# A change to a kernel

A Trainium2 kernel in Tile for eight cores. Each change is traced through the code before it is run; then its result is given, and at the end why.

## The inputs

From the reference program:

~~~python
D_MODEL = 1024
BATCH = 1
SEQ = 2048
DEPTH = 2
CHUNK = 64
HEAD_DIM = 64
ROPE_THETA = 10000.0
EPS = 1e-6
NEG_INF = -1e30
A_Q_HEADS = 8
A_KV_HEADS = 2
A_WINDOW = 128
A_WIN_CHUNKS = A_WINDOW // CHUNK
B_HEADS = 8
B_PREV_CHUNKS = 8
B_MAX_REL = 128
C_HEADS = 8
C_V_DIM = 2 * HEAD_DIM
Q_BLOCK = 128
A_Q = A_Q_HEADS * HEAD_DIM
A_KV = A_KV_HEADS * HEAD_DIM
A_W = A_Q
B_W = B_HEADS * HEAD_DIM
EVEN_IN = A_Q + 2 * A_KV + A_W + 4 * B_W
EVEN_MIX = A_W + B_W
C_QK = C_HEADS * 2 * HEAD_DIM
C_W = C_HEADS * C_V_DIM
ODD_IN = 2 * C_QK + 2 * C_W
N_EVEN = (DEPTH + 1) // 2
N_ODD = DEPTH // 2
EVEN_SIZES = (A_Q, A_KV, A_KV, A_W, B_W, B_W, B_W, B_W)
kernel_name = "chunk_causal_hybrid_swa_relbias_diffattn"
_drawn_inputs = setup_float32
def setup_float32(seed: int = 0) -> dict:
    key = jax.random.key(0)
    ks = jax.random.split(key, 24)
    f32 = jnp.float32
    def gain(k, shape):
        return jnp.ones(shape, f32) + 0.02 * jax.random.normal(k, shape, f32)
    return {
        "x": jax.random.normal(ks[0], (BATCH, SEQ, D_MODEL), f32),
        "ev_norm": gain(ks[1], (N_EVEN, D_MODEL)),
        "ev_w_in": jax.random.normal(ks[2], (N_EVEN, D_MODEL, EVEN_IN), f32) * D_MODEL ** -0.5,
        "ev_w_out": jax.random.normal(ks[3], (N_EVEN, EVEN_MIX, D_MODEL), f32) * EVEN_MIX ** -0.5,
        "ev_a_q_norm": gain(ks[4], (N_EVEN, HEAD_DIM)),
        "ev_a_k_norm": gain(ks[5], (N_EVEN, HEAD_DIM)),
        "ev_a_sinks": jax.random.normal(ks[6], (N_EVEN, A_Q_HEADS), f32),
        "ev_b_q_norm": gain(ks[7], (N_EVEN, HEAD_DIM)),
        "ev_b_k_norm": gain(ks[8], (N_EVEN, HEAD_DIM)),
        "ev_b_rel_bias": 0.5 * jax.random.normal(ks[9], (N_EVEN, B_HEADS, 2 * B_MAX_REL + 1), f32),
        "od_norm": gain(ks[10], (N_ODD, D_MODEL)),
        "od_w_in": jax.random.normal(ks[11], (N_ODD, D_MODEL, ODD_IN), f32) * D_MODEL ** -0.5,
        "od_w_out": jax.random.normal(ks[12], (N_ODD, C_W, D_MODEL), f32) * C_W ** -0.5,
        "od_q_norm": gain(ks[13], (N_ODD, HEAD_DIM)),
        "od_k_norm": gain(ks[14], (N_ODD, HEAD_DIM)),
        "od_lambda_q1": 0.1 * jax.random.normal(ks[15], (N_ODD, HEAD_DIM), f32),
        "od_lambda_k1": 0.1 * jax.random.normal(ks[16], (N_ODD, HEAD_DIM), f32),
        "od_lambda_q2": 0.1 * jax.random.normal(ks[17], (N_ODD, HEAD_DIM), f32),
        "od_lambda_k2": 0.1 * jax.random.normal(ks[18], (N_ODD, HEAD_DIM), f32),
        "od_subln": gain(ks[19], (N_ODD, C_V_DIM)),
    }
def setup_float32(seed=0):
    import zlib
    import numpy as np
    out = dict(_drawn_inputs(seed))
    spreads = {}
    factors = {'ev_norm': 8.0,
     'ev_a_q_norm': 8.0,
     'ev_a_k_norm': 8.0,
     'ev_a_sinks': 8.0,
     'ev_b_q_norm': 8.0,
     'ev_b_k_norm': 8.0,
     'ev_b_rel_bias': 2.875,
     'od_norm': 3.695,
     'od_q_norm': 7.012,
     'od_k_norm': 7.223,
     'od_lambda_q1': 2.692,
     'od_lambda_k1': 3.707,
     'od_lambda_q2': 2.876,
     'od_lambda_k2': 5.849,
     'od_subln': 8.0}
    for name, (base, spread) in spreads.items():
        noise = np.random.default_rng([zlib.crc32(name.encode()), seed]).standard_normal(out[name].shape)
        drawn = base * np.exp(spread * noise) if base else spread * noise
        out[name] = __import__('jax').numpy.asarray(drawn.astype(out[name].dtype))
    for name, factor in factors.items():
        out[name] = (out[name] * factor).astype(out[name].dtype)
    return out
def setup_inputs():
    return {k: jnp.asarray(v).astype(jnp.bfloat16) for k, v in setup_float32(0).items()}
~~~

## The kernel

This version passes the check below.

~~~python
import math
import numpy as np
import concourse.bass as bass
import concourse.tile as tile
from concourse import mybir
from concourse.masks import make_identity
F32 = mybir.dt.float32
F16 = mybir.dt.float16
BF16 = mybir.dt.bfloat16
ACT = mybir.ActivationFunctionType
ALU = mybir.AluOpType
AX = mybir.AxisListType
S, D, P, NT = 2048, 1024, 128, 16
EPS = 1e-6
BIG = 60000.0
GROUPS = [list(range(8))]
EVEN_OFF = dict(aq=0, ak=512, av=640, ag=768, bq=1280, bk=1792, bv=2304, bg=2816)
def input_shard_spec():
    eight = ("core_a", "core_b", "hbm")
    return {
        "ev_a_sinks": (None, eight),
        "ev_b_rel_bias": (None, eight, None),
    }
def _tables():
    inv = 1.0 / (10000.0 ** (np.arange(0, 64, 2, dtype=np.float32) / np.float32(64)))
    ang = np.arange(S, dtype=np.float32)[:, None] * inv[None, :].astype(np.float32)
    cos, sin = np.cos(ang).astype(np.float32), np.sin(ang).astype(np.float32)
    tok = lambda a: np.ascontiguousarray(a.reshape(NT, P, 32).transpose(1, 0, 2))
    ch = np.arange(S) // 64
    oh16 = (ch[None, :] % 16 == np.arange(16)[:, None]).astype(np.float32)
    oh32 = (ch[None, :] == np.arange(32)[:, None]).astype(np.float32)
    qa = np.zeros((16, S), np.float32)
    qb = np.zeros((32, S), np.float32)
    for t in range(NT):
        for cq in (2 * t, 2 * t + 1):
            cols = slice(cq * 64, cq * 64 + 64)
            okA = {(cq - j) % 16 for j in range(3)}
            okB = {(cq - j) % 16 for j in range(9)}
            for j in range(16):
                qa[j, cols] = 0.0 if j in okA else -BIG
                qb[j, cols] = 0.0 if j in okB else -BIG
            for c in range(2 * t - 8, 2 * t - 2):
                qb[16 + c % 16, cols] = 1.0
    qc = np.where(np.arange(32)[:, None] <= ch[None, :], 0.0, -BIG).astype(np.float32)
    auxA = np.stack([qa, oh16 * BIG], 1)
    auxB = np.stack([qb, np.concatenate([oh16 * BIG, oh16], 0)], 1)
    auxC = np.zeros((64, 2, S), np.float32)
    auxC[0, 1] = 1.0
    auxC[1:33] = np.stack([qc, oh32 * BIG], 1)
    return tok(cos), tok(sin), auxA.astype(np.float16), auxB.astype(np.float16), auxC.astype(np.float16)
def kernel(tc, ins, outs):
    nc = tc.nc
    out = outs[0]
    cos_np, sin_np, auxA_np, auxB_np, auxC_np = _tables()
    cos_d = nc.inline_tensor(cos_np, name="cos_tab")
    sin_d = nc.inline_tensor(sin_np, name="sin_tab")
    auxA_d = nc.inline_tensor(auxA_np, name="aux_a")
    auxB_d = nc.inline_tensor(auxB_np, name="aux_b")
    auxC_d = nc.inline_tensor(auxC_np, name="aux_c")
    lam_init = 0.8 - 0.6 * math.exp(-0.3)
    V, A, G, PE = nc.vector, nc.scalar, nc.gpsimd, nc.tensor
    pid = nc.partition_id()
    from contextlib import ExitStack
    with ExitStack() as es:
        es.enter_context(nc.allow_non_contiguous_dma(reason="small gathers"))
        es.enter_context(nc.allow_low_precision(reason="fp16 operands"))
        cst = es.enter_context(tc.tile_pool(name="cst", bufs=1))
        wk = es.enter_context(tc.tile_pool(name="wk", bufs=3))
        sm = es.enter_context(tc.tile_pool(name="sm", bufs=6))
        l1s = ExitStack()
        l1p = l1s.enter_context(tc.tile_pool(name="l1p", bufs=1))
        xo = cst.tile([P, 2, D], BF16, name="xo")
        mhalf = cst.tile([P, 4], F32, name="mhalf")
        V.memset(mhalf[:], -0.5)
        warm = cst.tile([P, 1], F32, name="warm")
        A.activation(warm[:], mhalf[:, 0:1], ACT.Exp)
        g1 = cst.tile([P, D], BF16, name="g1", tag="gd")
        nc.sync.dma_start(out=xo[:, 0, :], in_=ins["x"][0, bass.ds(pid * 128, 128), :])
        A.dma_start(out=g1[:], in_=ins["ev_norm"][0].partition_broadcast(P))
        nc.sync.dma_start(out=xo[:, 1, :], in_=ins["x"][0, bass.ds(pid * 128 + 1024, 128), :])
        def bload(ap1d, n, name, q=G):
            t = cst.tile([P, n], BF16, name=name)
            q.dma_start(out=t[:], in_=ap1d.partition_broadcast(P))
            return t
        gaq = bload(ins["ev_a_q_norm"][0], 64, "gaq")
        gak = bload(ins["ev_a_k_norm"][0], 64, "gak")
        gbq = bload(ins["ev_b_q_norm"][0], 64, "gbq")
        gbk = bload(ins["ev_b_k_norm"][0], 64, "gbk")
        gq2 = bload(ins["od_q_norm"][0], 64, "gq2")
        gk2 = bload(ins["od_k_norm"][0], 64, "gk2")
        cosT = cst.tile([P, NT, 32], F32, name="cosT", tag="yr0")
        sinT = cst.tile([P, NT, 32], F32, name="sinT", tag="yr1")
        nc.sync.dma_start(out=cosT[:], in_=cos_d[:])
        nc.sync.dma_start(out=sinT[:], in_=sin_d[:])
        w1 = cst.tile([P, 8, 512], BF16, name="w1")
        w1v = ins["ev_w_in"][0].rearrange("(k p) n -> p k n", p=P)
        kvh = (pid // 4) * 64
        hq = pid * 64
        secs = [("aq", hq), ("bq", hq), ("ak", kvh), ("bk", hq), ("av", kvh), ("bv", hq), ("ag", hq), ("bg", hq)]
        for j, (nm, off) in enumerate(secs):
            nc.sync.dma_start(out=w1[:, :, j * 64:(j + 1) * 64], in_=w1v[:, :, bass.ds(off + EVEN_OFF[nm], 64)])
        idb = cst.tile([P, P], BF16, name="idb")
        make_identity(nc, idb[:])
        idh = cst.tile([P, P], F16, name="idh")
        V.tensor_copy(idh[:], idb[:])
        QK2 = cst.tile([P, 2, 2, S], F16, name="QK2")
        hT = [cst.tile([P, 1024], F16, name=f"hT{h}") for h in range(2)]
        yT = [cst.tile([P, 8, 128], F16, name=f"yT{h}") for h in range(2)]
        x2 = cst.tile([P, 2, D], F32, name="x2")
        def rms_scale(dst, ssq, inv_n, eps, n):
            t = sm.tile([P, n], F32, name="rms_t", tag=f"rms{n}")
            V.tensor_scalar(t[:], ssq, inv_n, eps, ALU.mult, ALU.add)
            G.tensor_tensor(dst, t[:], mhalf[:, 0:n], ALU.pow)
        def a2a(src, dst):
            with tc.collective(replica_groups=GROUPS, shared_outs=[dst[:]], sems=1) as cc:
                (recv,) = cc.sems
                inc = cc.remote_dma_broadcast_einops(dst[:], src[:], remote_sem=recv, rearrange="R p S c -> S p R c")
                cc.wait_inc(recv, inc, acquire=[dst[:]])
        def gather(src, dst):
            with tc.collective(replica_groups=GROUPS, shared_outs=[dst[:]], sems=1) as cc:
                (recv,) = cc.sems
                inc = cc.remote_dma_broadcast_einops(dst[:], src[:], remote_sem=recv, repeat="R p f -> S p R f")
                cc.wait_inc(recv, inc, acquire=[dst[:]])
        ps_ = es.enter_context(tc.tile_pool(name="ps1", bufs=1, space=bass.MemoryType.PSUM))
        class PS:
            def tile(self, shape, dt, name=None, tag=None):
                tag = tag or name
                return ps_.tile(shape, dt, name=name, tag=tag, bufs={"pj": 2, "S": 2}.get(tag, 1))
        ps = PS()
        hn = {}
        def norm(src, gain, h):
            h16 = wk.tile([P, D], F16, name="h16", bufs=1)
            ss = sm.tile([P, 1], F32, name="ss2")
            A.activation(h16[:], src, ACT.Square, accum_out=ss[:])
            rs = sm.tile([P, 1], F32, name="rs2")
            rms_scale(rs[:], ss[:], 1.0 / D, EPS, 1)
            V.scalar_tensor_tensor(h16[:], src, rs[:], gain[:], ALU.mult, ALU.mult)
            hn[h] = h16
        def norm_a(src, h):
            h16 = wk.tile([P, D], F16, name="h16", bufs=1)
            ss = sm.tile([P, 1], F32, name="ss2")
            A.activation(h16[:], src, ACT.Square, accum_out=ss[:])
            rs = sm.tile([P, 1], F32, name="rs2")
            rms_scale(rs[:], ss[:], 1.0 / D, EPS, 1)
            hn[h] = (h16, rs)
        def norm_b(src, gain, h):
            h16, rs = hn[h]
            V.scalar_tensor_tensor(h16[:], src, rs[:], gain[:], ALU.mult, ALU.mult)
            hn[h] = h16
        def spread(h, dst):
            h16 = hn[h]
            th = ps.tile([P, 8, P], F16, name="thp", tag="pt")
            for k in range(8):
                PE.transpose(th[:, k, :], h16[:, k * P:(k + 1) * P], idh[:])
            A.copy(hT[h][:], th[:].rearrange("p k c -> p (k c)"))
            gather(hT[h], dst)
        hA1 = [cst.tile([P, 8, 1024], F16, name=f"hB{h}", tag=f"xh{h}") for h in range(2)]
        for h in range(2):
            norm(xo[:, h, :], g1, h)
            spread(h, hA1[h])
        QKa = l1p.tile([P, 2, S], F16, name="QKa")
        QKb = l1p.tile([P, 2, S], F16, name="QKb")
        V.memset(QKa[64:128], 0.0)
        V.memset(QKb[0:64], 0.0)
        nc.sync.dma_start(out=QKa[64:80], in_=auxA_d[:])
        nc.sync.dma_start(out=QKb[0:32], in_=auxB_d[:])
        rel = ins["ev_b_rel_bias"]
        T = nc.dram_tensor("rel_ext", [1, 384], BF16)
        r1 = rel[0, 0:1, :]
        nc.sync.dma_start(out=T[0:1, 0:256], in_=r1[:, 1:257])
        nc.sync.dma_start(out=T[0, 256:383].unsqueeze(1), in_=r1[0, 256:257].partition_broadcast(127))
        biasn = l1p.tile([P, 256], BF16, name="biasn")
        hk = wk.tile([P, 256], BF16, name="hk", tag="th", bufs=2)
        nc.sync.dma_start(out=hk[:], in_=bass.AP(T[:].tensor, 0, [[1, P], [1, 256]]))
        V.tensor_copy(biasn[:], hk[:, ::-1])
        cfb = cst.tile([P, 1], BF16, name="cfb")
        V.memset(cfb[:], 1.0)
        nc.sync.dma_start(out=cfb[16:32], in_=r1[0, 256:257].partition_broadcast(16))
        V.tensor_scalar(QKb[0:32, 0, :], QKb[0:32, 0, :], cfb[0:32], None, ALU.mult)
        sinkb = cst.tile([P, 1], BF16, name="sinkb")
        nc.sync.dma_start(out=sinkb[:], in_=ins["ev_a_sinks"][0].partition_broadcast(P))
        sink = cst.tile([P, 1], F32, name="sink")
        V.tensor_copy(sink[:], sinkb[:])
        nsk = cst.tile([P, 2], F32, name="nsk")
        V.memset(nsk[:], 3.0e38)
        V.tensor_scalar(nsk[:, 0:1], sinkb[:], -1.0, None, ALU.mult)
        def rope_tables(gq, gk, nm, pool):
            g = cst.tile([P, 2, 64], F32, name="gt" + nm)
            gn = cst.tile([P, 2, 64], F32, name="gn" + nm)
            V.tensor_scalar(g[:, 0, :], gq[:], 0.125, None, ALU.mult)
            V.tensor_copy(g[:, 1, :], gk[:])
            V.tensor_scalar(gn[:, :, 0:32], g[:, :, 32:64], -1.0, None, ALU.mult)
            V.tensor_copy(gn[:, :, 32:64], g[:, :, 0:32])
            c = pool.tile([P, NT, 2, 64], F32, name="C" + nm)
            s = pool.tile([P, NT, 2, 64], F32, name="Sn" + nm)
            for j in range(2):
                for tab, gg, dst in ((cosT, g, c), (sinT, gn, s)):
                    V.tensor_tensor(
                        dst[:, :, j, :].rearrange("p t (h d) -> p t h d", h=2),
                        tab[:].unsqueeze(2).to_broadcast([P, NT, 2, 32]),
                        gg[:, j, :].rearrange("p (h d) -> p h d", h=2).unsqueeze(1).to_broadcast([P, NT, 2, 32]),
                        ALU.mult)
            return c, s
        C1, S1 = rope_tables(gaq, gak, "1", l1p)
        gb = cst.tile([P, 2, 64], F32, name="gb")
        V.tensor_scalar(gb[:, 0, :], gbq[:], 0.125, None, ALU.mult)
        V.tensor_copy(gb[:, 1, :], gbk[:])
        w2 = cst.tile([P, 8, 512], BF16, name="w2")
        w2v = ins["od_w_in"][0].rearrange("(k p) n -> p k n", p=P)
        for j in range(4):
            nc.sync.dma_start(out=w2[:, :, j * 128:(j + 1) * 128], in_=w2v[:, :, bass.ds(pid * 128 + j * 1024, 128)])
        wo1 = cst.tile([P, 8, D], BF16, name="wo1", tag="wo")
        nc.sync.dma_start(out=wo1[0:64], in_=ins["ev_w_out"][0, 0:512, :].rearrange("(r p) n -> p r n", p=64))
        nc.sync.dma_start(out=wo1[64:128], in_=ins["ev_w_out"][0, 512:1024, :].rearrange("(r p) n -> p r n", p=64))
        g2 = cst.tile([P, D], BF16, name="g2", tag="gd")
        nc.sync.dma_start(out=g2[:], in_=ins["od_norm"][0].partition_broadcast(P))
        sub = bload(ins["od_subln"][0], 128, "sub", nc.sync)
        for m in range(2):
            nc.sync.dma_start(out=QK2[0:64, m], in_=auxC_d[:])
        subs = cst.tile([P, 128], F32, name="subs")
        V.tensor_scalar(subs[:], sub[:], 0.5 * (1.0 - lam_init), None, ALU.mult)
        lqs = [bload(ins["od_lambda_" + n][0], 64, "l" + n, nc.sync) for n in ("q1", "k1", "q2", "k2")]
        lsum = cst.tile([P, 2], F32, name="lsum")
        ltmp = cst.tile([P, 64], F32, name="ltmp")
        for j in range(2):
            V.tensor_tensor(ltmp[:], lqs[2 * j][:], lqs[2 * j + 1][:], ALU.mult)
            V.tensor_reduce(lsum[:, j:j + 1], ltmp[:], AX.X, ALU.add)
        lexp = cst.tile([P, 2], F32, name="lexp")
        A.activation(lexp[:], lsum[:], ACT.Exp)
        nlam = cst.tile([P, 1], F32, name="nlam")
        V.tensor_tensor(nlam[:], lexp[:, 1:2], lexp[:, 0:1], ALU.subtract)
        V.tensor_scalar(nlam[:], nlam[:], -lam_init, None, ALU.add)
        yr = [cst.tile([P, 8, 128], F16, name=f"yr{h}", tag=f"yr{h}") for h in range(2)]
        V1 = l1p.tile([P, NT, 128], F16, name="V1")
        V2 = cst.tile([P, NT, 130], F16, name="V2")
        V.memset(V2[:, :, 128:130], 1.0)
        SG = cst.tile([P, NT, 128], F16, name="SG")
        hA = [cst.tile([P, 8, 1024], F16, name=f"hA{h}", tag=f"xh{h}") for h in range(2)]
        def qk_norm(pj, eps):
            sq = wk.tile([P, 256], F32, name="sq", bufs=2)
            A.activation(sq[:], pj[:, 0:256], ACT.Square)
            ss = sm.tile([P, 4], F32, name="ss")
            V.tensor_reduce(ss[:], sq[:].rearrange("p (g d) -> p g d", g=4), AX.X, ALU.add)
            rs = sm.tile([P, 4], F32, name="rs")
            rms_scale(rs[:], ss[:], 1.0 / 64, eps, 4)
            qn = wk.tile([P, 4, 64], F32, name="qn", bufs=2)
            V.tensor_tensor(qn[:], pj[:, 0:256].rearrange("p (g d) -> p g d", g=4),
                            rs[:].unsqueeze(2).to_broadcast([P, 4, 64]), ALU.mult)
            return qn
        def put_qk(ps, qk16, dlo, dhi, t):
            tq = ps.tile([P, 2, P], F16, name="tq", tag="x")
            for j in range(2):
                PE.transpose(tq[:, j, :], qk16[:, j * 128:(j + 1) * 128], idh[:])
            c = slice(t * P, (t + 1) * P)
            V.tensor_copy(dlo[0:64, :, c], tq[0:64])
            A.copy(dhi[64:128, :, c], tq[64:128])
        st = {}
        rt2 = []
        dr = {}
        def live(t):
            return 0 <= t < NT
        def project1(t, ks):
            if not live(t):
                return
            if ks[0] == 0:
                st[t] = dict(pj=ps.tile([P, 512], F32, name="pj"))
            pj = st[t]["pj"]
            for k in ks:
                PE.matmul(pj[:], hA1[t // 8][:, t % 8, k * P:(k + 1) * P], w1[:, k, :], start=(k == 0), stop=(k == 7))
        def squares1(t):
            if not live(t):
                return
            d = st[t]
            d["sq"] = wk.tile([P, 256], F32, name="sq", bufs=2)
            A.activation(d["sq"][:], d["pj"][:, 0:256], ACT.Square)
        def gates1(t):
            if not live(t):
                return
            d = st[t]
            A.activation(V1[:, t, :], d["pj"][:, 256:384], ACT.Copy, scale=0.5)
            d["th"] = wk.tile([P, 128], F32, name="th", bufs=2)
            A.activation(d["th"][:], d["pj"][:, 384:512], ACT.Tanh, scale=0.5)
            ss = sm.tile([P, 4], F32, name="ss")
            V.tensor_reduce(ss[:], d["sq"][:].rearrange("p (g d) -> p g d", g=4), AX.X, ALU.add)
            d["rs"] = sm.tile([P, 4], F32, name="rs")
            rms_scale(d["rs"][:], ss[:], 1.0 / 64, EPS, 4)
        def swish1(t):
            if not live(t):
                return
            d = st[t]
            d["sg"] = wk.tile([P, 128], F32, name="sg", bufs=6)
            V.scalar_tensor_tensor(d["sg"][:], d["th"][:], 1.0, d["pj"][:, 384:512], ALU.add, ALU.mult)
        def rotate1(t):
            if not live(t):
                return
            d = st[t]
            qn = wk.tile([P, 4, 64], F32, name="qn", bufs=2)
            V.tensor_tensor(qn[:], d["pj"][:, 0:256].rearrange("p (g d) -> p g d", g=4),
                            d["rs"][:].unsqueeze(2).to_broadcast([P, 4, 64]), ALU.mult)
            qk16 = wk.tile([P, 2, 2, 64], F16, name="qk16")
            q4 = qn[:].rearrange("p (a b) d -> p a b d", a=2)
            G.tensor_tensor(qk16[:, :, 1, :], q4[:, :, 1, :], gb[:], ALU.mult)
            t1 = wk.tile([P, 2, 64], F32, name="t1", bufs=2)
            t2 = wk.tile([P, 2, 64], F32, name="t2", bufs=2)
            G.tensor_tensor(t1[:], q4[:, :, 0, :], C1[:, t], ALU.mult)
            for h in range(2):
                G.tensor_tensor(t2[:, :, h * 32:h * 32 + 32], q4[:, :, 0, 32 - h * 32:64 - h * 32],
                                S1[:, t, :, h * 32:h * 32 + 32], ALU.mult)
            G.tensor_tensor(qk16[:, :, 0, :], t1[:], t2[:], ALU.add)
            d["qk"] = qk16
        def turn1(t):
            if live(t):
                put_qk(ps, st[t]["qk"][:].rearrange("p a b d -> p (a b d)"), QKa, QKb, t)
        def geom1(t):
            n0 = max(0, t - 1)
            nn = (t + 1 - n0) * P
            f0 = max(0, t - 4)
            nf = max(0, (t - 1 - f0)) * P
            return n0, nn, f0, nf, 256 - nn, 512 - nn, 512 + nf
        def score1(t):
            if not live(t):
                return
            n0, nn, f0, nf, a0, b0, b1 = geom1(t)
            Sx = ps.tile([P, 1024], F32, name="Sx", tag="S")
            q = slice(t * P, (t + 1) * P)
            PE.matmul(Sx[:, a0:256], QKa[:, 0, q], QKa[:, 1, n0 * P:(t + 1) * P], start=True, stop=True)
            PE.matmul(Sx[:, b0:512], QKb[:, 0, q], QKb[:, 1, n0 * P:(t + 1) * P], start=True, stop=False)
            PE.matmul(Sx[:, b0:512], idb[:], biasn[:, 256 - nn:256], start=False, stop=True)
            if nf:
                PE.matmul(Sx[:, 512:b1], QKb[:, 0, q], QKb[:, 1, f0 * P:f0 * P + nf], start=True, stop=True)
            st[t]["S"] = Sx
        def peaks1(t):
            if not live(t):
                return
            n0, nn, f0, nf, a0, b0, b1 = geom1(t)
            Sx = st[t]["S"]
            nm = sm.tile([P, 2], F32, name="nm")
            V.tensor_reduce(nm[:, 0:1], Sx[:, a0:256], AX.X, ALU.max, negate=True)
            V.tensor_reduce(nm[:, 1:2], Sx[:, b0:b1], AX.X, ALU.max, negate=True)
            V.tensor_tensor(nm[:], nm[:], nsk[:], ALU.min)
            st[t]["nm"] = nm
        def exps1(t):
            if not live(t):
                return
            n0, nn, f0, nf, a0, b0, b1 = geom1(t)
            d = st[t]
            Sx, nm = d["S"], d["nm"]
            d["p"] = p = wk.tile([P, 1024], F16, name="p1", bufs=2)
            d["l"] = l = sm.tile([P, 2], F32, name="l")
            d["es"] = es = sm.tile([P, 1], F32, name="es")
            A.activation(p[:, a0:256], Sx[:, a0:256], ACT.Exp, bias=nm[:, 0:1], accum_out=l[:, 0:1])
            A.activation(p[:, b0:b1], Sx[:, b0:b1], ACT.Exp, bias=nm[:, 1:2], accum_out=l[:, 1:2])
            A.activation(es[:], sink[:], ACT.Exp, bias=nm[:, 0:1])
        def sums1(t):
            if not live(t):
                return
            d = st[t]
            V.tensor_tensor(d["l"][:, 0:1], d["l"][:, 0:1], d["es"][:], ALU.add)
            d["r"] = sm.tile([P, 2], F32, name="r")
            V.reciprocal(d["r"][:], d["l"][:])
        def flip1(t):
            if not live(t):
                return
            n0, nn, f0, nf, a0, b0, b1 = geom1(t)
            d = st[t]
            cols = [a0 + i * P for i in range(nn // P)] + [b0 + i * P for i in range(nn // P)] + [512 + i * P for i in range(nf // P)]
            d["pt"] = ps.tile([P, 8, P], F16, name="pt")
            for i, c in enumerate(cols):
                PE.transpose(d["pt"][:, i, :], d["p"][:, c:c + P], idh[:])
        def land1(t):
            if not live(t):
                return
            n0, nn, f0, nf, a0, b0, b1 = geom1(t)
            n = 2 * (nn // P) + nf // P
            d = st[t]
            d["pts"] = wk.tile([P, 8, P], F16, name="pts", bufs=2)
            A.copy(d["pts"][:, 0:n, :], d["pt"][:, 0:n, :])
        def mix1(t):
            if not live(t):
                return
            n0, nn, f0, nf, a0, b0, b1 = geom1(t)
            d = st[t]
            kts = [n0 + i for i in range(nn // P)] * 2 + [f0 + i for i in range(nf // P)]
            na, n = nn // P, len(kts)
            o = ps.tile([P, 128], F32, name="o", tag="x")
            for i in range(n):
                lo = 0 if i < na else 64
                PE.matmul(o[:, lo:lo + 64], d["pts"][:, i, :], V1[:, kts[i], lo:lo + 64],
                          start=(i == 0 or i == na), stop=(i == na - 1 or i == n - 1))
            d["y"] = y = wk.tile([P, 128], F16, name="y1")
            for j in range(2):
                c = slice(j * 64, j * 64 + 64)
                V.scalar_tensor_tensor(y[:, c], o[:, c], d["r"][:, j:j + 1], d["sg"][:, c], ALU.mult, ALU.mult)
        def tail1(t):
            if not live(t):
                return
            y = st.pop(t)["y"]
            ty = ps.tile([P, P], F16, name="ty", tag="x")
            PE.transpose(ty[:], y[:], idh[:])
            dr[t] = ty
        def drop1(t):
            if live(t):
                V.tensor_copy(yT[t // 8][:, t % 8, :], dr.pop(t)[:])
        pos = {}
        def out1(h, n, tag):
            pos[h, n] = po = ps.tile([P, 512], F32, name="po", tag=tag)
            c = slice(n * 512, (n + 1) * 512)
            for k in range(8):
                PE.matmul(po[:], yr[h][:, k, :], wo1[:, k, c], start=(k == 0), stop=(k == 7))
        def add1(h, n):
            c = slice(n * 512, (n + 1) * 512)
            V.tensor_tensor(x2[:, h, c], pos.pop((h, n))[:], xo[:, h, c], ALU.add)
        def project2(t, ks):
            if not live(t):
                return
            if ks[0] == 0:
                st[t] = dict(pj=ps.tile([P, 512], F32, name="pj", tag=("pj", "S")[t % 2]))
            pj = st[t]["pj"]
            for k in ks:
                PE.matmul(pj[:], hA[t // 8][:, t % 8, k * P:(k + 1) * P], w2[:, k, :], start=(k == 0), stop=(k == 7))
        def gates2(t):
            if not live(t):
                return
            d = st[t]
            sq = wk.tile([P, 256], F32, name="sq", bufs=2)
            A.activation(sq[:], d["pj"][:, 0:256], ACT.Square)
            A.copy(V2[:, t, 0:128], d["pj"][:, 256:384])
            th = wk.tile([P, 128], F32, name="th", bufs=2)
            A.activation(th[:], d["pj"][:, 384:512], ACT.Tanh, scale=0.5)
            ss = sm.tile([P, 4], F32, name="ss")
            V.tensor_reduce(ss[:], sq[:].rearrange("p (g d) -> p g d", g=4), AX.X, ALU.add)
            d["rs"] = sm.tile([P, 4], F32, name="rs")
            rms_scale(d["rs"][:], ss[:], 1.0 / 64, EPS, 4)
            sg = wk.tile([P, 128], F32, name="sg", bufs=6)
            V.scalar_tensor_tensor(sg[:], th[:], 1.0, d["pj"][:, 384:512], ALU.add, ALU.mult)
            V.tensor_tensor(SG[:, t, :], sg[:], subs[:], ALU.mult)
        def rotate2(t):
            if not live(t):
                return
            C2, S2 = rt2
            d = st[t]
            qn = wk.tile([P, 4, 64], F32, name="qn", bufs=2)
            V.tensor_tensor(qn[:], d["pj"][:, 0:256].rearrange("p (g d) -> p g d", g=4),
                            d["rs"][:].unsqueeze(2).to_broadcast([P, 4, 64]), ALU.mult)
            q4 = qn[:].rearrange("p (a b) d -> p a b d", a=2)
            t1 = wk.tile([P, 2, 2, 64], F32, name="u1", tag="t1", bufs=2)
            t2 = wk.tile([P, 2, 2, 64], F32, name="u2", tag="t2", bufs=2)
            bc = lambda a, n: a.unsqueeze(2).to_broadcast([P, 2, 2, n])
            for hh, E in ((0, G), (1, V)):
                E.tensor_tensor(t2[:, :, :, hh * 32:hh * 32 + 32], q4[:, :, :, 32 - hh * 32:64 - hh * 32],
                                bc(S2[:, t, :, hh * 32:hh * 32 + 32], 32), ALU.mult)
            V.tensor_tensor(t1[:], q4, bc(C2[:, t], 64), ALU.mult)
            qk16 = wk.tile([P, 256], F16, name="qk16b", tag="qk16")
            G.tensor_tensor(qk16[:], t1[:].rearrange("p a b d -> p (a b d)"), t2[:].rearrange("p a b d -> p (a b d)"), ALU.add)
            d["qk"] = qk16
        def turn2(t):
            if not live(t):
                return
            qk16 = st.pop(t)["qk"]
            tq = ps.tile([P, 2, P], F16, name="tq", tag="x")
            for j in range(2):
                PE.transpose(tq[:, j, :], qk16[:, j * 128:(j + 1) * 128], idh[:])
            c = slice(t * P, (t + 1) * P)
            for m in range(2):
                A.copy(QK2[64:128, m, :, c], tq[m * 64:m * 64 + 64])
        def step1(s):
            land1(s - 5)
            gates1(s - 1)
            project1(s, (0, 1, 2))
            drop1(s - 6)
            sums1(s - 5)
            turn1(s - 2)
            swish1(s - 1)
            if s == 15:
                add1(0, 0)
                add1(0, 1)
            exps1(s - 4)
            if s == 15:
                norm_a(x2[:, 0, :], 0)
            project1(s, (3, 4))
            score1(s - 3)
            rotate1(s - 1)
            if s == 16:
                norm_b(x2[:, 0, :], g2, 0)
                spread(0, hA[0])
            if s == 13:
                a2a(yT[0], yr[0])
            mix1(s - 5)
            peaks1(s - 3)
            project1(s, (5, 6, 7))
            squares1(s)
            flip1(s - 4)
            tail1(s - 5)
            if s == 14:
                out1(0, 0, "S")
                out1(0, 1, "pt")
        rt2.extend(rope_tables(gq2, gk2, "2", cst))
        with tc.manual_schedule(engines={mybir.EngineType.PE, mybir.EngineType.Activation, mybir.EngineType.DVE, mybir.EngineType.Pool}):
            def step2(s_):
                project2(s_, (0, 1, 2, 3, 4, 5, 6))
                turn2(s_ - 3)
                project2(s_, (7,))
                gates2(s_)
                rotate2(s_ - 1)
            LAP = 2
            for s_ in range(NT + 6):
                step1(s_)
                if s_ >= NT + 6 - LAP:
                    step2(s_ - (NT + 6 - LAP))
            a2a(yT[1], yr[1])
            for s_ in range(LAP, NT):
                step2(s_)
                if s_ == LAP:
                    out1(1, 0, "S")
                    out1(1, 1, "pt")
                    add1(1, 0)
                    add1(1, 1)
                    norm_a(x2[:, 1, :], 1)
                    norm_b(x2[:, 1, :], g2, 1)
                if s_ == LAP + 1:
                    spread(1, hA[1])
        l1s.close()
        wo2 = cst.tile([P, 8, D], BF16, name="wo2", tag="wo")
        nc.sync.dma_start(out=wo2[:], in_=ins["od_w_out"][0].rearrange("(r p) n -> p r n", p=P))
        l2p = es.enter_context(tc.tile_pool(name="l2p", bufs=1, reuse_waits="tile"))
        wc = es.enter_context(tc.tile_pool(name="wc", bufs=2, reuse_waits="tile"))
        yT2 = [l2p.tile([P, 8, 128], F16, name=f"zT{h}") for h in range(2)]
        yr2 = [l2p.tile([P, 8, 128], F16, name=f"zr{h}") for h in range(2)]
        fin = [l2p.tile([P, D], BF16, name=f"fin{h}") for h in range(2)]
        s2 = {}
        def unit_list(i):
            return [(i, k0, min(i + 1, k0 + 4)) for k0 in range(0, i + 1, 4)]
        def scores2(u):
            i, k0, k1 = u
            d = s2.setdefault(i, {})
            w = (k1 - k0) * P
            q = slice(i * P, (i + 1) * P)
            d["S"] = Sx = ps.tile([P, 2, 512], F32, name="Sa", tag="S")
            for m in range(2):
                PE.matmul(Sx[:, m, 0:w], QK2[:, m, 0, q], QK2[:, m, 1, k0 * P:k1 * P], start=True, stop=True)
        def peaks2(u):
            i, k0, k1 = u
            d = s2[i]
            w = (k1 - k0) * P
            n = i // 4 + 1
            if k0 == 0:
                d["nm16"] = sm.tile([P, 2], F16, name="nm16")
                if n > 1:
                    d["nm"] = sm.tile([P, 2, 4], F32, name="nm2")
            dst = d["nm"][:, :, k0 // 4] if n > 1 else d["nm16"][:]
            V.tensor_reduce(dst, d["S"][:, :, 0:w], AX.X, ALU.max, negate=True)
            if k1 == i + 1 and n > 1:
                V.tensor_reduce(d["nm16"][:], d["nm"][:, :, 0:n], AX.X, ALU.min)
        def row2(i):
            d = s2[i]
            for m in range(2):
                PE.matmul(d["S"][0:1, 0, m * P:(m + 1) * P], d["nm16"][:, m:m + 1], idh[:], start=True, stop=True)
        def seat2(i):
            A.copy(QK2[0:1, :, 0, i * P:(i + 1) * P], s2[i].pop("S")[0:1, 0, 0:256].rearrange("p (m c) -> p m c", m=2))
        def flip2(u, m):
            i, k0, k1 = u
            q = slice(i * P, (i + 1) * P)
            St = ps.tile([P, 4, P], F32, name="St", tag="pj")
            for k in range(k0, k1):
                PE.matmul(St[:, k - k0, :], QK2[:, m, 1, k * P:(k + 1) * P], QK2[:, m, 0, q], start=True, stop=True)
            pm = wc.tile([P, 4, P], F16, name="pm", bufs=6)
            A.activation(pm[:, 0:k1 - k0], St[:, 0:k1 - k0], ACT.Exp)
            return pm
        def mix2(u, m, pm):
            i, k0, k1 = u
            d = s2[i]
            if "o" not in d:
                d["o"] = ps.tile([P, 260], F32, name="o", tag=("x", "pt")[rank[i] % 2])
            for k in range(k0, k1):
                PE.matmul(d["o"][:, m * 130:m * 130 + 129], pm[:, k - k0, :], V2[:, k, 0:129],
                          start=(k == 0 and m == 0), stop=(k == i and m == 1))
        def blend2(i):
            d = s2[i]
            o = d["o"]
            w = sm.tile([P, 4], F32, name="w2s")
            A.activation(w[:, 0:1], o[:, 128:129], ACT.Copy, scale=nlam[:])
            A.copy(w[:, 1:2], o[:, 258:259])
            A.activation(w[:, 2:3], o[:, 128:129], ACT.Copy, scale=math.sqrt(EPS))
            t2 = wc.tile([P, 128], F32, name="t2b", bufs=2)
            A.activation(t2[:], o[:, 130:258], ACT.Copy, scale=w[:, 0:1])
            A.activation(w[:, 3:4], w[:, 2:3], ACT.Square, scale=w[:, 1:2])
            d["w"], d["t2"] = w, t2
        def join2(i):
            d = s2[i]
            d["oc"] = oc = wc.tile([P, 128], F32, name="oc", bufs=3)
            V.scalar_tensor_tensor(oc[:], d["o"][:, 0:128], d["w"][:, 1:2], d["t2"][:], ALU.mult, ALU.add)
            d["ep"] = d["w"][:, 3:4]
        def scale2(i):
            d = s2[i]
            jk = wc.tile([P, 128], F32, name="jk", bufs=1)
            ss = sm.tile([P, 1], F32, name="sso")
            A.activation(jk[:], d["oc"][:], ACT.Square, accum_out=ss[:])
            d["og"] = og = wc.tile([P, 128], F32, name="og", bufs=2)
            G.tensor_tensor(og[:], d["oc"][:], SG[:, i, :], ALU.mult)
            t = sm.tile([P, 1], F32, name="rst")
            G.tensor_scalar(t[:], ss[:], 1.0 / 128, d["ep"], ALU.mult, ALU.add)
            rs = sm.tile([P, 1], F32, name="rso")
            G.tensor_tensor(rs[:], t[:], mhalf[:, 0:1], ALU.pow)
            d["f"] = rs
        def shape2(i):
            d = s2[i]
            d["y"] = y = wc.tile([P, 128], F16, name="y2", bufs=6)
            G.tensor_scalar(y[:], d["og"][:], d["f"][:], None, ALU.mult)
        def tail2(grp):
            ty = ps.tile([P, 4, P], F16, name="ty2", tag="S")
            for n, i in enumerate(grp):
                PE.transpose(ty[:, n, :], s2.pop(i)["y"][:], idh[:])
            s2["ty", grp] = ty
        def drop2(grp):
            i = grp[0]
            A.copy(yT2[i // 8][:, i % 8:i % 8 + len(grp), :], s2.pop(("ty", grp))[:, 0:len(grp)])
        fa = [cst.tile([P, 2, 8, 512], BF16, name=f"fa{h}", tag=f"xh{h}") for h in range(2)]
        po2 = {}
        def out2(h, n, ks):
            c = slice(n * 512, (n + 1) * 512)
            if ks[0] == 0:
                po2[h, n] = ps.tile([P, 512], F32, name="po2", tag="S")
            po = po2[h, n]
            for k in ks:
                PE.matmul(po[:], yr2[h][:, k, :], wo2[:, k, c], start=(k == 0), stop=(k == 7))
            if ks[-1] == 7:
                V.tensor_tensor(fin[h][:, c], po[:], x2[:, h, c], ALU.add)
        def deliver(h, n):
            c = slice(n * 512, (n + 1) * 512)
            gather(fin[h][:, c], fa[h][:, n])
            ov = out[0, h * 1024:(h + 1) * 1024, c].rearrange("(r p) d -> p r d", p=P)
            nc.sync.dma_start(out=ov, in_=fa[h][:, n])
        order = list(range(8)) + list(range(15, 7, -1))
        rank = {i: n for n, i in enumerate(order)}
        clans = [(0, 1, 2, 3), (4, 5, 6, 7), (12, 13, 14, 15), (9, 10, 11), (8,)]
        units = [u for i in order for u in unit_list(i)]
        NU = len(units)
        AHEAD = 6
        plan = {}
        def at_tick(j, kind, f, *a):
            plan.setdefault((j, kind), []).append((f, a))
        def fire(j, kind):
            for f, a in plan.pop((j, kind), []):
                f(*a)
        LO, HI = (0, 1, 2, 3), (4, 5, 6, 7)
        def arrive(j, grp):
            drop2(grp)
            if 7 in grp:
                a2a(yT2[0], yr2[0])
                for n in range(2):
                    at_tick(j + 4 + 3 * n, "pe", out2, 0, n, LO)
                    at_tick(j + 5 + 3 * n, "pe", out2, 0, n, HI)
                    at_tick(j + 6 + 3 * n, "pe", deliver, 0, n)
            if grp == clans[-1]:
                a2a(yT2[1], yr2[1])
                for n in range(2):
                    out2(1, n, LO + HI)
                    deliver(1, n)
        def ask(a, j):
            if a < NU:
                u = units[a]
                scores2(u)
                peaks2(u)
                if u[2] == u[0] + 1:
                    at_tick(j + 2, "mid", row2, u[0])
                    at_tick(j + 2, "mid", seat2, u[0])
        with tc.manual_schedule(engines={mybir.EngineType.PE, mybir.EngineType.Activation, mybir.EngineType.DVE, mybir.EngineType.Pool}):
            step2(NT)
            for a in range(AHEAD):
                fire(a - AHEAD, "mid")
                ask(a, a - AHEAD)
                if a in (1, 3):
                    step2(NT + (a + 1) // 2)
            j, held = 0, None
            while j < NU or held or plan:
                now = []
                for m in range(2):
                    if j < NU:
                        now.append(flip2(units[j], m))
                    if held:
                        mix2(held[0], m, held[1][m])
                    if m == 0:
                        fire(j, "mid")
                fire(j, "pe")
                fire(j, "act")
                ask(j + AHEAD, j)
                fire(j, "dve")
                if held and held[0][2] == held[0][0] + 1:
                    i = held[0][0]
                    at_tick(j + 1, "act", blend2, i)
                    at_tick(j + 1, "dve", join2, i)
                    at_tick(j + 2, "act", scale2, i)
                    at_tick(j + 2, "dve", shape2, i)
                    for grp in clans:
                        if i == max(grp, key=lambda t: rank[t]):
                            at_tick(j + 4, "pe", tail2, grp)
                            at_tick(j + 4, "act", arrive, j + 4, grp)
                held = (units[j], now) if j < NU else None
                j += 1
~~~

## The check

Each version is built for the chip and then run in the instruction-level simulator with its race detector on. The run must end, and the outputs must be finite and agree with the reference within bounds. A version can fail by a data race, a semaphore race, a deadlock, NaN or inf, wrong values, a read of memory that it has not written, or a refusal by the build. The simulator fills memory that was never written with NaN and refuses most reads of bytes that still belong to an earlier tile. Tile gives a tile its slot at its first write; tiles of one tag take their slots in the order in which the code first writes them, while other ready work may be reordered; a deadlock over slots is found when the kernel is built.

## Change 1, to the kernel above

~~~diff
--- before.py
+++ after.py
@@ -136,20 +136,27 @@
             rms_scale(rs[:], ss[:], 1.0 / D, EPS, 1)
             V.scalar_tensor_tensor(h16[:], src, rs[:], gain[:], ALU.mult, ALU.mult)
             hn[h] = h16
-        def norm_a(src, h):
-            h16 = wk.tile([P, D], F16, name="h16", bufs=1)
-            ss = sm.tile([P, 1], F32, name="ss2")
-            A.activation(h16[:], src, ACT.Square, accum_out=ss[:])
+        nsq = {}
+        def power(h, n):
+            if n == 0:
+                nsq[h] = (wk.tile([P, D], F16, name="h16", bufs=1), sm.tile([P, 2], F32, name="ss4"))
+            h16, ss = nsq[h]
+            c = slice(n * 512, (n + 1) * 512)
+            A.activation(h16[:, c], x2[:, h, c], ACT.Square, accum_out=ss[:, n:n + 1])
+        def norm_a(h):
+            h16, ss = nsq[h]
+            st_ = sm.tile([P, 1], F32, name="ss2")
+            V.tensor_tensor(st_[:], ss[:, 0:1], ss[:, 1:2], ALU.add)
             rs = sm.tile([P, 1], F32, name="rs2")
-            rms_scale(rs[:], ss[:], 1.0 / D, EPS, 1)
+            rms_scale(rs[:], st_[:], 1.0 / D, EPS, 1)
             hn[h] = (h16, rs)
         def norm_b(src, gain, h):
             h16, rs = hn[h]
             V.scalar_tensor_tensor(h16[:], src, rs[:], gain[:], ALU.mult, ALU.mult)
             hn[h] = h16
-        def spread(h, dst):
+        def spread(h, dst, tag="pt"):
             h16 = hn[h]
-            th = ps.tile([P, 8, P], F16, name="thp", tag="pt")
+            th = ps.tile([P, 8, P], F16, name="thp", tag=tag)
             for k in range(8):
                 PE.transpose(th[:, k, :], h16[:, k * P:(k + 1) * P], idh[:])
             A.copy(hT[h][:], th[:].rearrange("p k c -> p (k c)"))
@@ -368,7 +375,7 @@
             for i, c in enumerate(cols):
                 PE.transpose(d["pt"][:, i, :], d["p"][:, c:c + P], idh[:])
         def land1(t):
-            if not live(t):
+            if not live(t) or "pts" in st[t]:
                 return
             n0, nn, f0, nf, a0, b0, b1 = geom1(t)
             n = 2 * (nn // P) + nf // P
@@ -414,7 +421,7 @@
             if not live(t):
                 return
             if ks[0] == 0:
-                st[t] = dict(pj=ps.tile([P, 512], F32, name="pj", tag=("pj", "S")[t % 2]))
+                st[t] = dict(pj=ps.tile([P, 512], F32, name="pj", tag=("pj", "pj", "pt")[t % 3] if t < 8 else "S"))
             pj = st[t]["pj"]
             for k in ks:
                 PE.matmul(pj[:], hA[t // 8][:, t % 8, k * P:(k + 1) * P], w2[:, k, :], start=(k == 0), stop=(k == 7))
@@ -435,7 +442,7 @@
             V.scalar_tensor_tensor(sg[:], th[:], 1.0, d["pj"][:, 384:512], ALU.add, ALU.mult)
             V.tensor_tensor(SG[:, t, :], sg[:], subs[:], ALU.mult)
         def rotate2(t):
-            if not live(t):
+            if t not in st or "qk" in st[t]:
                 return
             C2, S2 = rt2
             d = st[t]
@@ -454,71 +461,66 @@
             G.tensor_tensor(qk16[:], t1[:].rearrange("p a b d -> p (a b d)"), t2[:].rearrange("p a b d -> p (a b d)"), ALU.add)
             d["qk"] = qk16
         def turn2(t):
-            if not live(t):
+            if t not in st or "qk" not in st[t]:
                 return
             qk16 = st.pop(t)["qk"]
-            tq = ps.tile([P, 2, P], F16, name="tq", tag="x")
+            tq = ps.tile([P, 2, P], F16, name="tq", tag="x" if t < 8 else "pj")
             for j in range(2):
                 PE.transpose(tq[:, j, :], qk16[:, j * 128:(j + 1) * 128], idh[:])
             c = slice(t * P, (t + 1) * P)
             for m in range(2):
                 A.copy(QK2[64:128, m, :, c], tq[m * 64:m * 64 + 64])
+        def regain(h, tags):
+            for n in range(2):
+                out1(h, n, tags[n])
+                add1(h, n)
+                power(h, n)
+            norm_a(h)
         def step1(s):
             land1(s - 5)
             gates1(s - 1)
             project1(s, (0, 1, 2))
             drop1(s - 6)
+            if s == 13:
+                a2a(yT[0], yr[0])
             sums1(s - 5)
             turn1(s - 2)
             swish1(s - 1)
-            if s == 15:
-                add1(0, 0)
-                add1(0, 1)
             exps1(s - 4)
             if s == 15:
-                norm_a(x2[:, 0, :], 0)
+                norm_b(x2[:, 0, :], g2, 0)
             project1(s, (3, 4))
             score1(s - 3)
             rotate1(s - 1)
-            if s == 16:
-                norm_b(x2[:, 0, :], g2, 0)
-                spread(0, hA[0])
-            if s == 13:
-                a2a(yT[0], yr[0])
             mix1(s - 5)
             peaks1(s - 3)
+            if s == 15:
+                spread(0, hA[0])
             project1(s, (5, 6, 7))
             squares1(s)
             flip1(s - 4)
             tail1(s - 5)
             if s == 14:
-                out1(0, 0, "S")
-                out1(0, 1, "pt")
+                land1(s - 4)
+                regain(0, ("S", "pt"))
         rt2.extend(rope_tables(gq2, gk2, "2", cst))
-        with tc.manual_schedule(engines={mybir.EngineType.PE, mybir.EngineType.Activation, mybir.EngineType.DVE, mybir.EngineType.Pool}):
-            def step2(s_):
-                project2(s_, (0, 1, 2, 3, 4, 5, 6))
-                turn2(s_ - 3)
-                project2(s_, (7,))
-                gates2(s_)
-                rotate2(s_ - 1)
-            LAP = 2
-            for s_ in range(NT + 6):
-                step1(s_)
-                if s_ >= NT + 6 - LAP:
-                    step2(s_ - (NT + 6 - LAP))
-            a2a(yT[1], yr[1])
-            for s_ in range(LAP, NT):
-                step2(s_)
-                if s_ == LAP:
-                    out1(1, 0, "S")
-                    out1(1, 1, "pt")
-                    add1(1, 0)
-                    add1(1, 1)
-                    norm_a(x2[:, 1, :], 1)
-                    norm_b(x2[:, 1, :], g2, 1)
-                if s_ == LAP + 1:
-                    spread(1, hA[1])
+        def step2(s_):
+            project2(s_, (0, 1, 2, 3, 4, 5, 6))
+            turn2(s_ - 3)
+            project2(s_, (7,))
+            gates2(s_)
+            rotate2(s_ - 1)
+        es.enter_context(tc.manual_schedule(engines={mybir.EngineType.PE, mybir.EngineType.Activation, mybir.EngineType.DVE, mybir.EngineType.Pool}))
+        for s_ in range(NT + 5):
+            step1(s_)
+            if s_ == NT + 3:
+                project2(0, tuple(range(8)))
+        drop1(NT - 1)
+        a2a(yT[1], yr[1])
+        gates2(0)
+        step2(1)
+        step2(2)
+        regain(1, ("S", "S"))
         l1s.close()
         wo2 = cst.tile([P, 8, D], BF16, name="wo2", tag="wo")
         nc.sync.dma_start(out=wo2[:], in_=ins["od_w_out"][0].rearrange("(r p) n -> p r n", p=P))
@@ -607,7 +609,7 @@
             d["y"] = y = wc.tile([P, 128], F16, name="y2", bufs=6)
             G.tensor_scalar(y[:], d["og"][:], d["f"][:], None, ALU.mult)
         def tail2(grp):
-            ty = ps.tile([P, 4, P], F16, name="ty2", tag="S")
+            ty = ps.tile([P, 4, P], F16, name="ty2", tag="pj")
             for n, i in enumerate(grp):
                 PE.transpose(ty[:, n, :], s2.pop(i)["y"][:], idh[:])
             s2["ty", grp] = ty
@@ -619,6 +621,7 @@
         def out2(h, n, ks):
             c = slice(n * 512, (n + 1) * 512)
             if ks[0] == 0:
+                seat(asked)
                 po2[h, n] = ps.tile([P, 512], F32, name="po2", tag="S")
             po = po2[h, n]
             for k in ks:
@@ -630,9 +633,9 @@
             gather(fin[h][:, c], fa[h][:, n])
             ov = out[0, h * 1024:(h + 1) * 1024, c].rearrange("(r p) d -> p r d", p=P)
             nc.sync.dma_start(out=ov, in_=fa[h][:, n])
-        order = list(range(8)) + list(range(15, 7, -1))
+        order = list(range(NT))
         rank = {i: n for n, i in enumerate(order)}
-        clans = [(0, 1, 2, 3), (4, 5, 6, 7), (12, 13, 14, 15), (9, 10, 11), (8,)]
+        clans = [(0, 1, 2, 3), (4, 5, 6, 7), (8, 9, 10, 11), (12, 13, 14), (15,)]
         units = [u for i in order for u in unit_list(i)]
         NU = len(units)
         AHEAD = 6
@@ -656,44 +659,67 @@
                 for n in range(2):
                     out2(1, n, LO + HI)
                     deliver(1, n)
-        def ask(a, j):
-            if a < NU:
-                u = units[a]
+        rows, asked = [], 0
+        def seat(upto):
+            while rows and rows[0][0] <= upto:
+                i = rows.pop(0)[1]
+                row2(i)
+                seat2(i)
+        def ask(n=1):
+            nonlocal asked
+            for _ in range(min(n, NU - asked)):
+                seat(asked - 2)
+                u = units[asked]
                 scores2(u)
                 peaks2(u)
                 if u[2] == u[0] + 1:
-                    at_tick(j + 2, "mid", row2, u[0])
-                    at_tick(j + 2, "mid", seat2, u[0])
-        with tc.manual_schedule(engines={mybir.EngineType.PE, mybir.EngineType.Activation, mybir.EngineType.DVE, mybir.EngineType.Pool}):
-            step2(NT)
-            for a in range(AHEAD):
-                fire(a - AHEAD, "mid")
-                ask(a, a - AHEAD)
-                if a in (1, 3):
-                    step2(NT + (a + 1) // 2)
-            j, held = 0, None
-            while j < NU or held or plan:
-                now = []
-                for m in range(2):
-                    if j < NU:
-                        now.append(flip2(units[j], m))
-                    if held:
-                        mix2(held[0], m, held[1][m])
-                    if m == 0:
-                        fire(j, "mid")
-                fire(j, "pe")
-                fire(j, "act")
-                ask(j + AHEAD, j)
-                fire(j, "dve")
-                if held and held[0][2] == held[0][0] + 1:
-                    i = held[0][0]
-                    at_tick(j + 1, "act", blend2, i)
-                    at_tick(j + 1, "dve", join2, i)
-                    at_tick(j + 2, "act", scale2, i)
-                    at_tick(j + 2, "dve", shape2, i)
-                    for grp in clans:
-                        if i == max(grp, key=lambda t: rank[t]):
-                            at_tick(j + 4, "pe", tail2, grp)
-                            at_tick(j + 4, "act", arrive, j + 4, grp)
-                held = (units[j], now) if j < NU else None
-                j += 1
+                    rows.append((asked, u[0]))
+                asked += 1
+        step2(3)
+        norm_b(x2[:, 1, :], g2, 1)
+        step2(4)
+        spread(1, hA[1], "S")
+        for s_ in range(5, 8):
+            step2(s_)
+            ask()
+        for s_ in range(8, 11):
+            rotate2(7)
+            turn2(s_ - 3)
+            ask(3)
+        seat(asked)
+        sown = {3: (8,), 4: (9,), 5: (10,), 6: (11,), 7: (12, 13), 8: (14, 15)}
+        j, held = 0, None
+        while j < NU or held or plan:
+            now = []
+            fire(j, "join")
+            assert j >= NU or units[j][0] not in [r[1] for r in rows]
+            for m in range(2):
+                if j < NU:
+                    now.append(flip2(units[j], m))
+                if held:
+                    mix2(held[0], m, held[1][m])
+                if m == 0:
+                    seat(asked - 2 if asked < NU else asked)
+            fire(j, "pe")
+            fire(j, "act")
+            for s_ in sown.get(j, ()):
+                step2(s_)
+            if 9 <= j <= 11:
+                rotate2(NT - 1)
+                turn2(j + 4)
+                ask(3)
+            elif j > 11:
+                ask()
+            fire(j, "dve")
+            if held and held[0][2] == held[0][0] + 1:
+                i = held[0][0]
+                at_tick(j + 1, "join", blend2, i)
+                at_tick(j + 1, "join", join2, i)
+                at_tick(j + 2, "act", scale2, i)
+                at_tick(j + 2, "dve", shape2, i)
+                for grp in clans:
+                    if i == max(grp, key=lambda t: rank[t]):
+                        at_tick(j + 4, "pe", tail2, grp)
+                        at_tick(j + 4, "act", arrive, j + 4, grp)
+            held = (units[j], now) if j < NU else None
+            j += 1
~~~

### Trace

1. Hunks in order.
 - `norm_a` is split into `power(h, n)` (half-row squares into `h16` and a new `sm` tile `ss4` [P,2]) and `norm_a(h)`. `spread` takes a PSUM tag.
 - `land1` skips a tile already landed.
 - `project2` tags: pj, pj, pt for t<8, then S.
 - `rotate2` and `turn2` are guarded by `st`; `turn2` uses x for t<8, pj after.
 - `regain` is added. `step1` moves a2a, norm, spread and out1.
 - One manual schedule is entered on `es`. The tail becomes `step1` to s=20, `drop1(15)`, a2a, then layer 2.
 - `tail2` moves from S to pj; `out2` calls `seat(asked)`; order becomes 0..15 with new clans.
 - `ask`, `seat`, `sown` and the main loop are new.

2. PSUM. S has 2 slots of [P,1024] F32, two banks each, so 4 banks; pj 2, pt 1, x 1: 8 banks. New users are [P,512] F32, [P,8,P] F16 and [P,4,P] F16, none above 2 KiB. No tag grows.

3. SBUF. The only new tag is `ss4`, 6 slots padded to 32 bytes, 192 bytes. With l1p open: cst about 138.8 KB, wk 24.8 KB, sm 3.3 KB, l1p 37.4 KB, near 204,320 bytes against about 212,800. This closes.

4. `power`. Does every half exist before `norm_a`? `regain` runs out1, add1, power for n=0 and 1, then `norm_a(h)` adds `ss[:, 0:1]` and `ss[:, 1:2]`. Both columns are written by `accum_out=ss[:, n:n + 1]`. `h16` (bufs=1): h=0 is consumed by the transposes of `spread(0, ...)` at s=15, and h=1 is allocated only after s=20.

5. Step s=13: `drop1(7)` precedes `a2a(yT[0], yr[0])`, so all eight columns of yT[0] are written. yr0 shares its slot with cosT, whose last reader is `rope_tables(gq2, ...)`, earlier in the text.

6. Step s=14: `flip1(10)` fills pt, then `land1(10)` empties it. S holds score 11, and score 10 was released by `exps1(10)` earlier in the step. `out1(0,0,"S")` takes that slot and `add1` frees it; `out1(0,1,"pt")` takes pt and `add1` frees it. At s=15 `land1(10)` returns because "pts" is set, and `mix1(10)` reads that tile. pts has 2 buffers: pts(9) was read by `mix1(9)` earlier at s=14.

7. Step s=15: `norm_b` on DVE, then `spread` on pt before `flip1(11)`; `A.copy` frees pt in between. `score1(12)` needs an S slot: po is gone and S(11) went at `exps1(11)`. hA[0] replaces hB0 in xh0, last read by `project1(7)`.

8. Step s=19: `project2(0, range(8))` sets a new st[0]; the old one was popped by `tail1(0)`. pj(14) and pj(15) were released by their swish and rotate at s=15 and 16. Step s=20 touches only t=14 and 15 (`live` rejects the rest). `tail1(15)` pops st[15], and the explicit `drop1(NT - 1)` writes the last column of yT[1] before its a2a. An omitted s=21 would have held only that drop.

9. Layer 2, t=0..7. Tags: 0 pj, 1 pj, 2 pt, 3 pj, 4 pj, 5 pt, 6 pj, 7 pj. pj(3) comes after `rotate2(0)` in step2(1). pt(2) comes after `land1(15)`, and pt(5) after `rotate2(2)` in step2(3). x: `turn2(0)` in step2(3) follows `drop1(15)`. `regain(1, ("S","S"))` finds both slots free after `exps1(15)`. `spread(1, hA[1], "S")` writes xh1 after `project1(15)`.

10. `l1s.close()` now falls inside the manual schedule. All readers of QKa, QKb, V1, C1, S1 and biasn precede it in the text, and l2p and wc come after with `reuse_waits="tile"`. Whether the builder objects to closing a pool there is not decided by the printed lines.

11. First asks. After step2(5), turned 0..2, unit 0. After step2(6), turned 0..3, unit 1. After step2(7), turned 0..4: `seat(0)` frees S(0), then unit 2. Then s_=8: `rotate2(7)`, `turn2(5)`, units 3,4,5 (i=3,4). s_=9: `rotate2(7)` returns on "qk"; `turn2(6)`, units 6,7,8 (i=5,6). s_=10: `turn2(7)`, units 9,10,11 (i=6,7). Every query and key column is turned before it is scored. qk16 peaks at tiles 5,6,7 against 3 buffers.

12. Can S starve? `seat(asked - 2)` runs before `scores2(asked)`, so of the two previous tiles the older is seated and popped; units without a row free theirs at `peaks2`. `seat(asked)` before the loop leaves both slots empty at asked=12.

13. Main loop, j=0..8, no ask. j=3: step2(8) on S; `turn2(5)` and `rotate2(7)` return since neither is in st. j=4: step2(9) takes the other slot, `rotate2(8)` frees the first. j=7 runs 12 and 13, j=8 runs 14 and 15; S(12) takes S(10)'s slot, released in step2(11). j=9: `rotate2(15)` frees the last S before `ask(3)`; qk16 holds 13,14,15.

14. Are rows seated before `flip2`? j=9 asks 12,13,14 (i=8), with 13 tiles or more turned; j=10 asks 15..17, where asked=16 gives `seat(14)` and seats i=8; j=11 asks 18..20 after `turn2(15)`. From j=12 asked starts at j+9, while a tile's last unit is at most j+3. At j=31 asked is 40 and `seat(asked)` seats tile 15, needed at j=36. The assert holds throughout. `scores2(i)` always precedes `seat2(i)`, so row 0 of Q is still zero when scored.

15. PSUM o. Tile i finishes mixing at tick T; `blend2` and `join2` run under "join" at T+1, before any mix. With alternating x and pt, tile i+2 begins at T+2 at the earliest. `start` occurs once per bank, at k=0, m=0, so the later m=1 columns find cleared bits and overwrite, as the PSUM page of the Trainium skill describes for groups in disjoint columns.

16. `tail2` on pj: both St tiles of the tick are read by their Exp before "pe", and `drop2` runs under "act" in the same tick, before `turn2` or the next `flip2`. y2 has 6 buffers; clan 0..3 is shaped at ticks 3..6 and flipped at 8, and tile 4 is shaped at 8 after "pe".

17. `out2` for h=0: tile 7's unit 11 is mixed at 12, so tail is at 16; LO at 20 and 23, HI at 21 and 24. At LO `seat(asked)` empties S; po takes one slot and the single `ask()` the other. HI at the next tick frees po before the next `scores2`. Suspicion closed. fa0 reuses hA[0], read last by `project2(7)`.

18. End: clan (12,13,14) drops at tick 40, (15) at 44, columns 4..6 and 7 of yT2[1]; then a2a and out2(1). `plan` empties and the loop stops. The names `asked` and `seat` used in `out2` are bound before its first call.

19. Weighing. The riskiest new access is the S slot shared by scores, the late `project2` and `out2`; `seat(asked - 2)` in `ask` and `seat(asked)` in `out2` close it. What remains is the pool closed within the manual schedule, on which nothing printed speaks against it. The forecast is a pass.

Verdict before the run: it passes the check (chance of passing: 82 in 100).

### Result

The version passed the check.

## Why change 1 passed

A near version deadlocked:

~~~text
concourse.bass_interp.DeadlockException: Deadlock detected!
Tile Sa_3167 (needed by I-3168, InstMatmult from kernel.py::542) is waiting for a slot of tag 'S' of pool 'ps1' (bufs=2); all of that tag's slots are held by Sa_3126, po2_3153.
If the tiles on a line above must be live at the same time, raise bufs= for their tag or give some of them another tag.
Core 0, ins I-3169, InstMatmult from kernel.py::542 deadlocked waiting for instruction I-3168, InstMatmult from kernel.py::542 to start in instruction I-3169
Core 0, ins I-3172, InstTensorReduce from kernel.py::553 deadlocked waiting for instruction I-3168, InstMatmult from kernel.py::542 to complete in instruction I-3172
[cut]
~~~

From that version to this one (the hunks that bear on the fault; 3 others are left out):

~~~diff
--- before.py
+++ after.py
@@ -622,4 +622,5 @@
             c = slice(n * 512, (n + 1) * 512)
             if ks[0] == 0:
+                seat(asked)
                 po2[h, n] = ps.tile([P, 512], F32, name="po2", tag="S")
             po = po2[h, n]
@@ -659,41 +660,32 @@
                     out2(1, n, LO + HI)
                     deliver(1, n)
-        def ask(a, j):
-            if a < NU:
-                u = units[a]
+        rows, asked = [], 0
+        def seat(upto):
+            while rows and rows[0][0] <= upto:
+                i = rows.pop(0)[1]
+                row2(i)
+                seat2(i)
+        def ask(n=1):
+            nonlocal asked
+            for _ in range(min(n, NU - asked)):
+                seat(asked - 2)
+                u = units[asked]
                 scores2(u)
                 peaks2(u)
                 if u[2] == u[0] + 1:
-                    at_tick(j + 2, "mid", row2, u[0])
-                    at_tick(j + 2, "mid", seat2, u[0])
+                    rows.append((asked, u[0]))
+                asked += 1
         step2(3)
         norm_b(x2[:, 1, :], g2, 1)
         step2(4)
         spread(1, hA[1], "S")
-        NA = 12
-        asked = 0
-        def ask_next(j, n=1):
-            nonlocal asked
-            for _ in range(n):
-                ask(asked, j)
-                asked += 1
-        tick = -30
         for s_ in range(5, 8):
             step2(s_)
-            fire(tick, "mid")
-            ask_next(tick, 1)
-            tick += 1
+            ask()
         for s_ in range(8, 11):
+            rotate2(7)
             turn2(s_ - 3)
-            if s_ == 8:
-                rotate2(7)
-            for _ in range(3):
-                fire(tick, "mid")
-                ask_next(tick, 1)
-                tick += 1
-        for _ in range(2):
-            fire(tick, "mid")
-            tick += 1
-        assert asked == NA
+            ask(3)
+        seat(asked)
         sown = {3: (8,), 4: (9,), 5: (10,), 6: (11,), 7: (12, 13), 8: (14, 15)}
         j, held = 0, None
~~~

The PSUM tag `S` has two slots, and `out2` holds one across two ticks: LO at 20 and 23, HI at 21 and 24. In the same "pe"-then-ask sequence as LO, the next `scores2` wants a slot.

At tick 23 `asked` is 32. Unit 31, the last of tile 13, was scored at tick 22. The mid-tick call only reaches `seat(30)`, so its score tile would stay held. `seat(asked)` in `out2` runs `row2` and `seat2` first, which pops that tile. `po2` then takes one slot and unit 32 the other, and HI at tick 24 releases `po2`.

The near version deferred the row with `at_tick(j + 2, "mid", row2, u[0])`. With unit 31 asked at tick 22, its release came at tick 24. Its message says all `S` slots are held by `Sa_3126` and `po2_3153` while `Sa_3167` waits. Both releases were issued later in the manual order than the waiting score. The tick numbers for that run are likely; the message names tiles, not ticks.

The rule comes from the message: tiles live together need enough slots. The build found the cycle, so no program reached a chip.

The trace in hindsight. No step's conclusion proved false here. Step 2's list of new PSUM users leaves out the [P,2,P] F16 tile that `turn2` now puts on `pj` from t=8, which is also under 2 KiB. Step 17 decided it: LO at 20 and 23, HI at 21 and 24, with `seat(asked)` emptying `S` before `po2` is allocated. Step 12 supplied the other half, that `seat(asked - 2)` frees the older score before each new one. Recounting gives the same 40 units, the same 204,320 bytes and the same `asked` of j+9 from tick 12.

Step 17 did not say which visit needs the call. At tick 20 unit 27 is already seated, so only tick 23 needs it for the first half.

Step 10 left open whether `l1s.close()` inside the manual schedule is accepted; the pass settles that for this build. No second fault was named.

To carry over. When a manually ordered kernel lets another user borrow a slot of a two-slot PSUM tag across ticks, check at each such borrow that every earlier tile's release is issued before the next allocation of that tag.
